# A change to a kernel

A Trainium2 kernel in Tile. Each change is traced through the code before it is run; then its result is given, and at the end why.

## The inputs

From the reference program:

~~~python
D_MODEL = 1024
BATCH = 1
SEQ = 1024
DEPTH = 1
MEM_LEN = 256
D_S5 = D_MODEL
S5_CH_PER_GROUP = 16
S5_GROUPS = D_S5 // S5_CH_PER_GROUP
S5_STATE = 64
D_M2 = 2 * D_MODEL
M2_HEADDIM = 64
M2_HEADS = D_M2 // M2_HEADDIM
M2_GROUPS = 4
M2_STATE = 128
M2_CONV = 4
M2_CHUNK = 128
D_XBC = D_M2 + 2 * M2_GROUPS * M2_STATE
XA_HEADS = 4
XA_HEADDIM = 128
D_XA = XA_HEADS * XA_HEADDIM
N_BRANCH = 3
D_FF = 2816
FFN_CONV = 3
D_IN = D_S5 + D_M2 + D_XBC + M2_HEADS + D_XA + N_BRANCH * D_MODEL
EPS = 1e-6
kernel_name = "hybrid_s5_ssd_xattn_gated_merge_convffn"
~~~

The reference program's inputs, by name, type and shape:

~~~text
x: float32 [1, 1024, 1024]
mem: float32 [1, 256, 1024]
norm_mix: float32 [1, 1024]
w_in: float32 [1, 1024, 9760]
s5_lambda_re: float32 [1, 64, 64]
s5_lambda_im: float32 [1, 64, 64]
s5_log_dt: float32 [1, 64]
s5_b_re: float32 [1, 64, 64, 16]
s5_b_im: float32 [1, 64, 64, 16]
s5_c_re: float32 [1, 64, 16, 64]
s5_c_im: float32 [1, 64, 16, 64]
s5_d: float32 [1, 1024]
w_a_val: float32 [1, 1024, 1024]
w_a_gate: float32 [1, 1024, 1024]
m2_conv_w: float32 [1, 4, 3072]
m2_conv_b: float32 [1, 3072]
m2_dt_bias: float32 [1, 32]
m2_a_log: float32 [1, 32]
m2_d: float32 [1, 32]
m2_norm: float32 [1, 2048]
w_b: float32 [1, 2048, 1024]
norm_mem: float32 [1, 1024]
w_kv: float32 [1, 1024, 1024]
w_c: float32 [1, 512, 1024]
w_out: float32 [1, 1024, 1024]
norm_ffn: float32 [1, 1024]
w_up: float32 [1, 1024, 5632]
ffn_conv_w: float32 [1, 3, 5632]
ffn_conv_b: float32 [1, 5632]
w_down: float32 [1, 2816, 1024]
norm_final: float32 [1024]
~~~

## The kernel

This version passes the check below. Parts that the changes do not touch are left out, as marked.

~~~python
from collections import deque
from contextlib import ExitStack
import concourse.bass as bass
import concourse.tile as tile
from concourse import mybir
from concourse._compat import with_exitstack
F32 = mybir.dt.float32
F32R = mybir.dt.float32r
I32 = mybir.dt.int32
AF = mybir.ActivationFunctionType
ALU = mybir.AluOpType
AX = mybir.AxisListType
PSUM = bass.MemoryType.PSUM
DRAM = bass.MemoryType.DRAM
P = 128
T = 1024
D = 1024
HALF = 512
KD = D // P
MEM = 256
EPS = 1e-6
DFF = 2816
NFF = DFF // P
C_U, C_Z, C_X, C_DT, C_Q, C_G = 0, 1024, 3072, 6144, 6176, 6688
NCH = 8
GELU_C = 0.7978845608028654
LOG2E = 1.4426950408889634
MAGIC = 12582912.0
class InOrder:
    def __init__(self, tc, engine):
        self.tc, self.engine, self.on, self.prev = tc, engine, False, None
    def _put(self, r):
        if self.on and self.prev is not None:
            self.tc.add_manual_dep(r.ins, self.prev.name,
                                   mybir.DependencyInfo(mybir.DependencyClass.NoSync, mybir.DependencyReason.SCHED_ONLY),
                                   reason="order")
        self.prev = r.ins
    def __getattr__(self, name):
        f = getattr(self.engine, name)
        def put(*args, **kw):
            r = f(*args, **kw)
            self._put(r)
            return r
        return put
@with_exitstack
def hybrid_layer(ctx: ExitStack, tc: tile.TileContext, a: dict, out: bass.AP, dbg: dict):
    nc = tc.nc
    V, S, G, TE, SY = (InOrder(tc, e) for e in (nc.vector, nc.scalar, nc.gpsimd, nc.tensor, nc.sync))
    ctx.enter_context(nc.allow_non_contiguous_dma(reason="small parameter layouts"))
    x = a["x"][0]
    w_in = a["w_in"][0]
    def pool(name, bufs=1, side="left", space=None):
        kw = {} if space is None else {"space": space}
        if space is None:
            kw["reuse_waits"] = "tile"
            kw["side"] = side
        return tc.tile_pool(name=name, bufs=bufs, **kw)
    cp = ctx.enter_context(pool("const"))
    wp = ctx.enter_context(pool("weights"))
    ep = ctx.enter_context(pool("epi"))
    banks = ExitStack()
    ctx.callback(lambda: banks.close())
    def set_banks(name, n_g, n_s):
        nonlocal banks, pg, ps
        banks.close()
        banks = ExitStack()
        pg = banks.enter_context(pool("pg" + name, bufs=2, space=PSUM)) if n_g else None
        ps = banks.enter_context(pool("ps" + name, bufs=n_s, space=PSUM))
    pg = ps = None
    set_banks("0", 2, 4)
    dp = ctx.enter_context(pool("dram", space=DRAM))
    def dram(name, shape):
        return dp.tile(shape, F32, name=name)
    ident = cp.tile([P, P], F32, name="ident")
    tri = cp.tile([P, P], F32, name="tri")
    ones = cp.tile([P, P], F32, name="ones")
    G.memset(ones, 1.0)
    G.affine_select(out=ident, in_=ones, pattern=[[1, P]], compare_op=ALU.is_equal,
                    fill=0.0, base=0, channel_multiplier=-1)
    G.affine_select(out=tri, in_=ones, pattern=[[1, P]], compare_op=ALU.is_ge,
                    fill=0.0, base=0, channel_multiplier=-1)
    def tt(o, i0, i1, op, e=V):
        e.tensor_tensor(out=o, in0=i0, in1=i1, op=op)
    def ts(o, i0, s1, op0, s2=None, op1=None, e=V):
        if s2 is None:
            e.tensor_scalar(out=o, in0=i0, scalar1=s1, scalar2=None, op0=op0)
        else:
            e.tensor_scalar(out=o, in0=i0, scalar1=s1, scalar2=s2, op0=op0, op1=op1)
    def stt(o, i0, s, i1, op0, op1):
        V.scalar_tensor_tensor(out=o, in0=i0, scalar=s, in1=i1, op0=op0, op1=op1)
    def copy(o, i, scale=1.0):
        S.activation(out=o, in_=i, func=AF.Copy, scale=scale)
    def split_into(h, l, src, scale=None, e=V):
        copy(h, src, 1.0 if scale is None else scale)
        if scale is None:
            tt(l, src, h.bitcast(F32), ALU.subtract, e)
        else:
            stt(l, src, scale, h.bitcast(F32), ALU.mult, ALU.subtract)
    def bc(ap, n):
        return ap.unsqueeze(len(ap.shape)).to_broadcast(list(ap.shape) + [n])
    def rsqrt(dst, ss, n, scale, tp):
        v = tp.tile([P, n], F32, tag="rs_v", name="rs_v", bufs=2)
        w = tp.tile([P, n], F32, tag="rs_w", name="rs_w", bufs=2)
        yi = tp.tile([P, n], I32, tag="rs_i", name="rs_i", bufs=2)
# ... lines 105 to 127 left out
    RING, RAWS = 6, 3
    RATE_S5, RATE_ATT, RATE_SSD = 1.0, 2.0, 1.75
    SSD_LAG = (7, 1)
    S5_LAG = (2, 1.5, 2, 0.5, 2, 3.5)
    U_PLAIN, FF_PLAIN = 4, 3
    G_S5, G_ATT, G_SSD = range(0, 9), range(9, 13), range(13, 24)
    def win(c0, m=P):
        return ("p", "w_in", 0, KD, c0, m)
# ... lines 136 to 155 left out
    PRODS = {"P1": ("A11", "B11"), "P2": ("A12", "B21"), "P6": ("S2", "T2"), "P5": ("S1", "T1"),
             "P7": ("S3", "T3"), "P3": ("S4", "B22"), "P4": ("A22", "T4")}
    CUT, NK = [0, 4, 8, 11], NFF // 2
    NC = len(CUT) - 1
    D_POOL = {"S1", "S2", "S3", "S4"}
# ... lines 161 to 174 left out
    def w_raw():
# ... lines 176 to 186 left out
        t = wp.tile(shape, F32, tag="wr", name="wr", bufs=RAWS)
        SY.dma_start(out=t, in_=a[nm][0][r0:r0 + nk * P, c0:c0 + m].rearrange("(k p) c -> p k c", p=P))
        rawt[n, r] = t
    def raw(n, r):
        while (n, r) not in rawt:
            w_raw()
        return rawt[n, r]
    def w_ent():
# ... lines 195 to 197 left out
        if jb[0] == "w":
            if e == "A12":
                r1, r2 = raw(n, 0), raw(n, 1)
                sm = {k: wns[0].tile([P, 4, P], F32, tag="wS", name="wS", bufs=5) for k in ("S1", "S2", "S3", "S4")}
# ... lines 202 to 218 left out
        h = wp.tile(shape, F32R, tag="wh", name="wh", bufs=RING)
        l = wp.tile(shape, F32R, tag="wl", name="wl", bufs=RING)
        split_into(h, l, src, e=G if jobs[n] in on_pool else V)
        ready.append((n, e, h, l))
    def take(job, e, live=0):
        n, e_ = ents[pos["use"]]
        assert jobs[n] == job and e_ == e, (jobs[n], e_, job, e)
        while pos["ent"] < min(pos["use"] - live + RING, len(ents)):
            if jobs[ents[pos["ent"]][0]][0] == "w" and not wns:
                break
            w_ent()
        while pos["raw"] < min(pos["freed"] + RAWS, len(raw_list)):
            w_raw()
        pos["use"] += 1
        _, _, h, l = ready.pop(0)
        return h, l
# ... lines 235 to 238 left out
    def step():
        while side:
            try:
                n = next(side[0])
                return 1.0 if n is None else n
            except StopIteration:
                side.popleft()
        return 1.0
    def finish():
        while side:
            step()
    def delay(n, fn):
        late.append([n, fn])
    def tick():
        run = []
        for d in late:
            d[0] -= 1
        while late and late[0][0] <= 0:
            run.append(late.pop(0)[1])
        for fn in run:
            fn()
        pace["credit"] = min(pace["credit"] + pace["rate"], pace["rate"] + 0.5)
        while pace["credit"] > 0 and side:
            pace["credit"] -= step()
    def flush():
        while late:
            late.pop(0)[1]()
    def mm3(o, pairs, first=True, last=True, again=False):
        n = len(pairs)
        for i, (ah, al, bh, bl) in enumerate(pairs):
            TE.matmul(o, ah, bh, start=first and i == 0, stop=False, skip_group_check=again)
            TE.matmul(o, ah, bl, start=False, stop=False, skip_group_check=again)
            TE.matmul(o, al, bh, start=False, stop=last and i == n - 1, skip_group_check=again)
    def gemm_fm(job, mv, by_rows=False):
        nk, m = job[3], job[5]
        ne = nk // 4
        es = [take(job, e, live=e) for e in range(ne)]
        o = pg.tile([P, T], F32, tag="g", name="g")
        for n in range(2 * ne):
            hf, e = (n % 2, n // 2) if by_rows else (n // ne, n % ne)
            h, l = es[e]
            mm3(o[0:m, hf * HALF:(hf + 1) * HALF], [(h[:, k, :], l[:, k, :]) + mv(4 * e + k, hf) for k in range(4)],
                first=e == 0, last=e == ne - 1)
            tick()
        return o
    def gemm_first(js, mv):
        es = [[take(jb, e, live=2 * n + e) for e in range(2)] for n, jb in enumerate(js)]
        os_ = []
        for n in range(len(js)):
            os_.append(pg.tile([P, T], F32, tag="g", name="g") if n < 2 else
                       [ps.tile([P, HALF], F32, tag="s", name="g3") for hf in range(2)])
        for hf in range(2):
            for o, ws in zip(os_, es):
                for e, (h, l) in enumerate(ws):
                    mm3(o[hf] if isinstance(o, list) else o[:, hf * HALF:(hf + 1) * HALF],
                        [(h[:, k, :], l[:, k, :]) + mv(4 * e + k, hf) for k in range(4)], first=e == 0, last=e == 1)
                    tick()
        return os_
    def gemm_halves(job, mv, epi):
        nk, m = job[3], job[5]
        es = [take(job, e, live=e) for e in range(nk // 4)]
        for hf in range(2):
            o = pg.tile([P, HALF], F32, tag="gh", name="gh")
            for e, (h, l) in enumerate(es):
                mm3(o[0:m], [(h[:, k, :], l[:, k, :]) + mv(4 * e + k, hf) for k in range(4)],
                    first=e == 0, last=e == len(es) - 1)
                tick()
            epi(slice(hf * HALF, (hf + 1) * HALF), o[0:m])
    def wino_run(pairs, ops, epi, last=None):
        def prod(o, job, e, op, first):
            h, l = take(job, e)
            bh, bl = ops[op]
            mm3(o, [(h[:, k, :], l[:, k, :], bh[:, k, :], bl[:, k, :]) for k in range(4)], first=first, again=not first)
            tick()
        def sc():
            return wns[0].tile([P, HALF], F32, tag="sc", name="sc", bufs=3)
        lo, hi = slice(0, HALF), slice(HALF, T)
        TE.on = True
        for n, jb in enumerate(("w", p) for p in pairs):
            A, B, C, E = (ps.tile([P, HALF], F32, tag="s", name="w" + k) for k in "ABCE")
            s1, s2 = sc(), sc()
            keep = last is not None and n == len(pairs) - 1
            ua, ub = ((ep if keep else wns[0]).tile([P, T], F32, tag="ev" if keep else "uu", name=u, bufs=4)
                      for u in ("ua", "ub"))
            prod(A, jb, "A11", "B11", True)
            copy(s1, A)
            prod(B, jb, "A12", "B21", True)
            tt(ua[:, lo], s1, B, ALU.add)
            prod(C, jb, "S1", "T1", True)
            copy(ub[:, hi], C)
            prod(A, jb, "S2", "T2", False)
            copy(s2, A)
            prod(E, jb, "A22", "T4", True)
            copy(ub[:, lo], E)
            prod(C, jb, "S4", "B22", False)
            tt(ua[:, hi], s2, C, ALU.add)
            prod(A, jb, "S3", "T3", False)
            tt(ub[:, hi], ub[:, hi], A, ALU.add)
            tt(ub[:, lo], ub[:, lo], A, ALU.add)
            if keep:
                last.append((n, ua, ub))
            else:
                epi(n, ua, ub)
        TE.on = False
    def wino_prep(b0, b1, t12, t3, t4, tmp, spill=None):
        for k in range(4):
            e1, e2, e3 = tmp(), tmp(), tmp()
            b11, b12, b21, b22 = e1[:, 0:HALF], e1[:, HALF:T], e2[:, 0:HALF], e2[:, HALF:T]
            t1, t2 = e3[:, 0:HALF], e3[:, HALF:T]
            for o, (h, l), kk in ((b11, b0, k), (b12, b1, k), (b21, b0, 4 + k), (b22, b1, 4 + k)):
                tt(o, h[:, kk, :].bitcast(F32), l[:, kk, :].bitcast(F32), ALU.add, G if kk < 4 else V)
            if spill is not None:
                SY.dma_start(out=spill[k], in_=b12)
            tt(t1, b12, b11, ALU.subtract)
# ... lines 353 to 359 left out
    def wino_ops(b0, b1, t12, t3):
        def part(t, i):
            return tuple(x[:, 4 * i:4 * i + 4, :] for x in t)
        return {"B11": part(b0, 0), "B21": part(b0, 1), "T4": part(b1, 0), "B22": part(b1, 1),
                "T1": part(t12, 0), "T2": part(t12, 1), "T3": t3}
    def open_wn(es, side="left"):
        wns.append(es.enter_context(pool("wn", side=side)))
        es.callback(wns.clear)
    def stash4():
        t = [ep.tile([P, T], F32, tag="ev", name="t4", bufs=4) for _ in range(2)]
        return [t[k // 2][:, k % 2 * HALF:(k % 2 + 1) * HALF] for k in range(4)]
    def uu_tmp():
        return wns[0].tile([P, T], F32, tag="uu", name="uut", bufs=4)
    def gain_row(v, gp):
        t = gp if isinstance(gp, bass.AP) else gp.tile([P, D], F32, tag="gain", name="gain")
        SY.dma_start(out=t, in_=v.partition_broadcast(P))
        return t
    def norm_x(xt, gain, hp_, bufs):
        ss = cp.tile([P, 1], F32, tag="nss", name="nss", bufs=2)
        rs = cp.tile([P, 1], F32, tag="nrs", name="nrs", bufs=2)
        hx = hp_.tile([P, D], F32, tag="ev", name="hx", bufs=bufs)
        S.activation(out=hx, in_=xt, func=AF.Square, accum_out=ss)
        rsqrt(rs, ss, 1, 1.0 / D, cp)
        if gain is None:
            ts(hx, xt, rs, ALU.mult)
        else:
            stt(hx, xt, rs, gain, ALU.mult, ALU.mult)
        return hx
    def norm_T(hx, dh, dl):
        for kq in range(2):
            pt = ps.tile([P, 4, P], F32, tag="s", name="pt")
            for k in range(4):
                TE.transpose(pt[:, k, :], hx[:, (kq * 4 + k) * P:(kq * 4 + k + 1) * P], ident)
            split_into(dh[:, kq * 4:kq * 4 + 4, :], dl[:, kq * 4:kq * 4 + 4, :], pt)
    def hl_tile(pl, shape, bufs, tag="hl"):
        h = pl.tile(shape, F32R, tag=tag + "H", name=tag + "H", bufs=bufs)
        l = pl.tile(shape, F32R, tag=tag + "L", name=tag + "L", bufs=bufs)
        return h, l
    stage_a = ExitStack()
    hp = stage_a.enter_context(pool("hT", side="right"))
    hB = [hl_tile(hp, [P, KD, HALF], 2) for _ in range(2)]
    s5e = ExitStack()
    s5p = s5e.enter_context(pool("s5p"))
    a1 = ExitStack()
    open_wn(a1)
    htp = a1.enter_context(pool("hTw", side="right"))
    t12 = hl_tile(htp, [P, KD, HALF], 1, "t12")
    t3 = hl_tile(htp, [P, 4, HALF], 1, "t3")
    gmix = wns[0].tile([P, D], F32, tag="gm", name="gmix")
    xts = [(ep if i < 4 else wns[0]).tile([P, D], F32, tag="ev" if i < 4 else "uu", name="xt", bufs=4) for i in range(8)]
# ... lines 410 to 415 left out
    sqd = pg.tile([P, T], F32, tag="g", name="sqd")
    dgs = wns[0].tile([P, 4, P], F32, tag="sc", name="dgs", bufs=3)
    def x_sq(i, ss, c):
        S.activation(out=sqd, in_=xts[i], func=AF.Square, accum_out=ss[:, c:c + 1])
    def x_rs(n):
        return (cp.tile([P, n], F32, tag="nss" + t, name="nss" + t, bufs=2) for t in "01")
    def x_T(i):
        hf, ii = divmod(i, 4)
        o = slice(ii * P, ii * P + P)
        for kq in range(2):
            pt = ps.tile([P, 4, P], F32, tag="s", name="pt")
            for k in range(4):
                xk = xts[i][:, (kq * 4 + k) * P:(kq * 4 + k + 1) * P]
                if hf == 0:
                    TE.matmul(pt[:, k, :], xk, dgs[:, ii, :], start=True, stop=True)
                else:
                    TE.transpose(pt[:, k, :], xk, ident)
            split_into(hB[hf][0][:, kq * 4:kq * 4 + 4, o], hB[hf][1][:, kq * 4:kq * 4 + 4, o], pt)
    for e in (V, S, G, TE):
        e.on = True
    for b in range(2):
        ss, rs = x_rs(2)
# ... lines 438 to 448 left out
    for e in (V, S, G, TE):
        e.on = False
    ss, rs = x_rs(4)
    for i in range(4):
# ... lines 453 to 457 left out
    def mv_h(k, hf):
        return hB[hf][0][:, k, :], hB[hf][1][:, k, :]
    def columns(name, rows):
        n = sum(r.shape[0] for r in rows)
        st = ep.tile([P, P], F32, tag="ev", name="colst", bufs=4)
        o = 0
        for r in rows:
            SY.dma_start(out=st[o:o + r.shape[0], :], in_=r)
            o += r.shape[0]
        pt = ps.tile([P, P], F32, tag="s", name="colps")
        TE.transpose(pt[:, 0:n], st[0:n, :], ident[0:n, 0:n])
        t = cp.tile([P, n], F32, name=name)
        V.tensor_copy(t, pt[:, 0:n])
        return t
    def chan(v):
        return v.rearrange("(m p) -> m p", p=P)
    colsA = columns("colsA", [chan(a["m2_conv_w"][0][j]) for j in range(4)] + [chan(a["m2_conv_b"][0])])
    halfA = cp.tile([P, 120], F32, name="halfA")
# ... lines 476 to 494 left out
    def cmul(o_r, o_i, ar_, ai_, br_, bi_, t1, t2, e=V):
        tt(t1, ar_, br_, ALU.mult, e)
        tt(t2, ai_, bi_, ALU.mult, e)
        tt(o_r, t1, t2, ALU.subtract, e)
        tt(t1, ar_, bi_, ALU.mult, e)
        tt(t2, ai_, br_, ALU.mult, e)
        tt(o_i, t1, t2, ALU.add, e)
    NP = 32
    keep = s5p.tile([P, 9 + 14, NP], F32, name="s5keep")
    fr, fi, ar, ai, a2r, a2i, a4r, a4i, r8 = (keep[:, i, :] for i in range(9))
    er, ei = keep[:, 9:16, :], keep[:, 16:23, :]
    dk = s5p.tile([32, NP], F32, name="s5dk")
    def s5_params():
        st0 = ep.tile([NP, 3 * P + 34], F32, tag="ev", name="s5stg", bufs=4)
# ... lines 509 to 517 left out
        pt = ps.tile([P, 4, 32], F32, tag="s", name="s5pt")
# ... lines 519 to 522 left out
        scr = ep.tile([P, 30, NP], F32, tag="ev", name="s5scr", bufs=4)
        it = iter(range(30))
        def small():
            return scr[:, next(it), :]
# ... lines 527 to 571 left out
        def unit(c_, s_):
            tt(t1, c_, c_, ALU.mult)
            tt(t2, s_, s_, ALU.mult)
            tt(t1, t1, t2, ALU.add)
            ts(t1, t1, -0.5, ALU.mult, 1.5, ALU.add)
            tt(c_, c_, t1, ALU.mult)
            tt(s_, s_, t1, ALU.mult)
# ... lines 579 to 615 left out
    def s5_work():
        with ExitStack() as es:
            sp = es.enter_context(pool("s5"))
            Tz = sp.tile([P, 16, NCH, 16], F32, name="s5T")
            G.memset(Tz, 0.0)
            bd = sp.tile([P, 2, NCH, 2, 16], F32, name="s5bd")
            G.memset(bd, 0.0)
            Hr = sp.tile([P, 8, P], F32, name="s5Hr")
            Hi = sp.tile([P, 8, P], F32, name="s5Hi")
# ... lines 625 to 628 left out
            def wt():
                return sp.tile([P, 4, P], F32, tag="w", name="s5w", bufs=5)
            def wv(n):
                return wt().rearrange("p j c -> p (j c)")[:, 0:8 * n].rearrange("p (j c) -> p j c", j=8)
            def fl(t, s0, n):
                return t.rearrange("p j s k -> p j (s k)")[:, :, s0 * 16:(s0 + n) * 16]
            def loads(q):
                jj = slice(8 * q, 8 * q + 8)
                braw = sp.tile([P, 2, 8, 16], F32, tag="braw", name="s5b")
                craw = ep.tile([P, 2, 2, 64], F32, tag="ev", name="s5c", bufs=4)
# ... lines 639 to 644 left out
                U = sp.tile([P, 16, P], F32, tag="U", name="s5U", bufs=2)
# ... lines 646 to 648 left out
            def powmul(tr, ti, jj, d0, s0, n, pr_, pi_):
                m = n * 16
                cmul(fl(tr, d0, n), fl(ti, d0, n), bc(pr_[:, jj], m), bc(pi_[:, jj], m),
                     fl(tr, s0, n), fl(ti, s0, n), wv(m), wv(m))
            def b_maps(jj, braw):
                BAr = sp.tile([P, 8, 8, 16], F32, tag="BAr", name="s5BAr")
                BAi = sp.tile([P, 8, 8, 16], F32, tag="BAi", name="s5BAi")
# ... lines 656 to 666 left out
            def c_transpose(craw):
                cps = ps.tile([P, 2, 8, 16], F32, tag="s", name="s5cps")
                for ri in range(2):
                    TE.transpose(cps[:, ri].rearrange("p j k -> p (j k)"),
                                 craw[:, ri].rearrange("p g c -> p (g c)"), ident)
                return cps
            def c_maps(jj, cps):
                CAr = sp.tile([P, 8, 9, 16], F32, tag="CAr", name="s5CAr")
                CAi = sp.tile([P, 8, 9, 16], F32, tag="CAi", name="s5CAi")
                V.tensor_copy(CAr[:, :, 0, :], cps[:, 0])
                V.tensor_copy(CAi[:, :, 0, :], cps[:, 1])
                powmul(CAr, CAi, jj, 1, 0, 1, ar, ai)
                powmul(CAr, CAi, jj, 2, 0, 2, a2r, a2i)
                powmul(CAr, CAi, jj, 4, 0, 4, a4r, a4i)
                powmul(CAr, CAi, jj, 8, 4, 1, a4r, a4i)
                return CAr, CAi
            def b_transpose(BA):
                BT = []
                for src, nm in zip(BA, ("BTr", "BTi")):
                    dst = sp.tile([P, 8, P], F32, tag=nm, name="s5" + nm)
                    for hh in range(2):
                        bps = ps.tile([P, 4, P], F32, tag="s", name="s5bps")
                        for j in range(4):
                            TE.transpose(bps[:, j, :], fl(src, 0, 8)[:, hh * 4 + j, :], ident)
                        copy(dst[:, hh * 4:hh * 4 + 4, :], bps)
                    BT.append(dst)
                return BT
            def lag_maps(q, CA):
                ksq = kS[q % 2]
                for hh in range(2):
                    kps = ps.tile([32, 4, P], F32, tag="s", name="s5kps")
# ... lines 698 to 702 left out
                    KT = wt()[0:32]
                    copy(KT, kps)
                    dg = sp.tile([32, 4, 16], F32, tag="dg", name="s5dg")
# ... lines 706 to 713 left out
            def phases(jj):
                Rr = sp.tile([P, 8, P], F32, tag="Rr", name="s5Rr")
                Ri = sp.tile([P, 8, P], F32, tag="Ri", name="s5Ri")
                G.memset(Rr[:, :, 0:1], 1.0)
                G.memset(Ri[:, :, 0:1], 0.0)
                return Rr, Ri
            def double(R, jj, ks):
                Rr, Ri = R
                tmp = ep.tile([P, 2, 8, 64], F32, tag="ev", name="s5ph", bufs=4)
                for k in ks:
                    n = 1 << k
                    cmul(Rr[:, :, n:2 * n], Ri[:, :, n:2 * n], bc(er[:, k, jj], n), bc(ei[:, k, jj], n),
                         Rr[:, :, 0:n], Ri[:, :, 0:n], tmp[:, 0, :, 0:n], tmp[:, 1, :, 0:n], G)
            def sums(hh, BT, U):
                s_ = []
                for nm, bt in zip(("s5sr", "s5si"), BT):
                    o = ps.tile([P, 4, P], F32, tag="s", name=nm)
                    for j in range(4):
                        jx = hh * 4 + j
                        for g2 in range(2):
                            pp = slice(g2 * 64, (g2 + 1) * 64)
                            TE.matmul(o[pp, j, :], bt[:, jx, pp], U[:, 2 * jx + g2, :], start=True, stop=True)
                    s_.append(o)
                return s_
# ... lines 738 to 753 left out
            def back(hh, R, W):
                hs = slice(hh * 4, hh * 4 + 4)
                (Rr, Ri), (Wr, Wi) = R, W
                n = P - 1
                c1, c2, c3, c4 = (wt()[:, :, 0:n] for _ in range(4))
                tt(c1, Wr[:, hs, 0:n], Rr[:, hs, 0:n], ALU.mult)
                tt(c2, Wi[:, hs, 0:n], Ri[:, hs, 0:n], ALU.mult)
                tt(Hr[:, hs, 1:P], c1, c2, ALU.subtract)
                tt(c3, Wr[:, hs, 0:n], Ri[:, hs, 0:n], ALU.mult)
                stt(c4, Wi[:, hs, 0:n], -1.0, Rr[:, hs, 0:n], ALU.mult, ALU.mult)
                tt(Hi[:, hs, 1:P], c4, c3, ALU.subtract)
            def outputs(hh, U, CA):
                yps = [ps.tile([P, 4, P], F32, tag="s", name="s5yp") for _ in range(2)]
                for j in range(4):
                    jx = hh * 4 + j
                    for g2 in range(2):
                        g = 2 * jx + g2
                        TE.matmul(yps[g2][:, j, :], Tz[:, g].rearrange("p t k -> p (t k)"), U[:, g, :],
                                  start=True, stop=False)
                    for cm, hm, last in ((CA[0], Hr, False), (CA[1], Hi, True)):
                        for g2 in range(2):
                            pp = slice(g2 * 64, (g2 + 1) * 64)
                            TE.matmul(yps[g2][:, j, :], fl(cm, 1, 8)[pp, jx, :], hm[pp, jx, :],
                                      start=False, stop=last)
                return yps
            def gelu(q, hh, yps):
                Y = sp.tile([P, 4, 2, P], F32, tag="Y", name="s5Y")
                for g2, yp in enumerate(yps):
                    e1 = Y[:, :, g2, :]
                    S.activation(out=e1, in_=yp, func=AF.Square)
                    ts(e1, e1, 0.044715, ALU.mult, 1.0, ALU.add)
                    tt(e1, e1, yp, ALU.mult)
                    S.activation(out=e1, in_=e1, func=AF.Tanh, scale=GELU_C)
                    stt(e1, e1, 1.0, yp, ALU.add, ALU.mult)
                return Y
            def y_store(q, hh, Y):
                gb = 16 * q + 8 * hh
                for t in range(8):
                    SY.dma_start(out=yv[:, gb:gb + 8, t, :],
                                 in_=Y[t * 16:(t + 1) * 16].rearrange("p j g c -> p (j g) c"))
            old = None
            nl = loads(0)
            yield
            for q in range(5):
# ... lines 798 to 801 left out
                if q < 4:
                    U, braw, craw = nl
                    BA = b_maps(jj, braw)
                    R = phases(jj)
# ... lines 806 to 814 left out
                if q < 4:
                    BT = b_transpose(BA)
                    double(R, jj, [6])
                    CA = c_maps(jj, cps)
# ... lines 819 to 834 left out
                W = [sp.tile([P, 8, P], F32, tag=t_, name="s5W") for t_ in ("BAr", "BAi")]
# ... lines 836 to 841 left out
    id16 = cp.tile([32, 16], F32, name="id16")
    tt(id16, ident[0:32, 0:16], ident[0:32, 16:32], ALU.add)
    def u_out(m, *os_):
        ut = ep.tile([P, NCH, P], F32, tag="ev", name="ut", bufs=4)
        n = P // len(os_)
        for i, o in enumerate(os_):
            copy(ut[:, :, i * n:(i + 1) * n], o.rearrange("p (c s) -> p s c", s=8))
        S.dma_start(out=uS[m * P:(m + 1) * P], in_=ut)
    def xc_store(m, t):
        g, sl = divmod(m, 4) if m < 16 else (m - 16, 4) if m < 20 else (m - 20, 5)
        if m >= 24:
            g, sl = (m - 24) // 4, 6 + m % 4
        SY.dma_start(out=xcS[g, :, :, sl, :].rearrange("c p t -> p c t"),
                     in_=t.rearrange("p (c t) -> p c t", t=P))
    def x_out(m, o):
        v = ep.tile([P, T], F32, tag="ev", name="xv", bufs=4)
        t = ep.tile([P, T], F32, tag="ev", name="xt", bufs=4)
        S.activation(out=v, in_=o, func=AF.Identity, scale=halfA[:, 72 + m:73 + m], bias=halfA[:, 96 + m:97 + m])
        for s in (1, 2, 3):
            c = (3 - s) * 24 + m
            stt(v[:, s:T], o[:, 0:T - s], halfA[:, c:c + 1], v[:, s:T], ALU.mult, ALU.add)
        S.activation(out=t, in_=v, func=AF.Tanh)
        stt(v, t, 1.0, v, ALU.add, ALU.mult)
        xc_store(m, v)
    def z_out(m, o):
        z = ep.tile([P, T], F32, tag="ev", name="zs", bufs=4)
        S.activation(out=z, in_=o, func=AF.Tanh, scale=0.5)
        stt(z, z, 1.0, o, ALU.add, ALU.mult)
        xc_store(24 + m, z)
# ... lines 871 to 882 left out
    def a1_epi(n, ua, ub):
        for (t, m), u in zip(a1_outs[n], (ua, ub)):
            out_fn[t](m, u)
    def mem_work():
        hxs = []
        for i in range(2):
            xt = ep.tile([P, D], F32, tag="ev", name="mt", bufs=4)
            SY.dma_start(out=xt, in_=a["mem"][0][i * P:(i + 1) * P, :])
            hxs.append(norm_x(xt, None, ep, 4))
        yield
        for kq in range(2):
            mt = ep.tile([P, 4, MEM], F32, tag="ev", name="memT", bufs=4)
            for k2 in range(2):
                pt = ps.tile([P, 2, MEM], F32, tag="s", name="pt")
# ... lines 897 to 903 left out
            SY.dma_start(out=memS[:, kq * 4:kq * 4 + 4, :], in_=mt)
        yield
    side.extend([s5_params(), mem_work()])
    pace.update(rate=0.2, credit=0.0)
    set_banks("1", 0, 8)
    a1_last = []
    wino_run(a1_pairs, wino_ops(hB[0], hB[1], t12, t3), a1_epi, a1_last)
    finish()
    for k in range(4):
        b12 = wns[0].tile([P, HALF], F32, tag="wS", name="b12", bufs=5)
        SY.dma_start(out=b12, in_=hbS[k])
        split_into(hB[1][0][:, k, :], hB[1][1][:, k, :], b12)
    a1.close()
    def gate_tile(m):
        t = ep.tile([P, T], F32, tag="ev", name="gt", bufs=4)
        gemm_halves(win(C_G + m * P), mv_h, lambda s, o: S.activation(out=t[:, s], in_=o, func=AF.Tanh, scale=0.5))
        SY.dma_start(out=gS[m // 8, m % 8], in_=t)
    set_banks("2", 1, 6)
    TE.on = SY.on = S.on = True
    s5 = s5_work()
    next(s5)
    a1_epi(*a1_last[0])
    side.append(s5)
    pace.update(rate=RATE_S5, credit=0.0)
    for m in range(4):
        t = ep.tile([P, T], F32, tag="ev", name="qt", bufs=4)
        gemm_halves(win(C_Q + m * P), mv_h, lambda s, o: copy(t[:, s], o))
        SY.dma_start(out=qS[m], in_=t)
    for m in G_S5:
        if m == G_S5[-1]:
            finish()
        gate_tile(m)
    s5e.close()
    S.on = False
    pace["rate"] = 0.0
    def att_work(tp, qT):
        w_kv = a["w_kv"][0]
        scale = 128 ** -0.5
        mh = tp.tile([P, KD, MEM], F32R, name="memH")
        ml = tp.tile([P, KD, MEM], F32R, name="memL")
        for k in range(0, KD, 4):
            r = ep.tile([P, 4, MEM], F32, tag="ev", name="mr", bufs=4)
            SY.dma_start(out=r, in_=memS[:, k:k + 4, :])
            split_into(mh[:, k:k + 4, :], ml[:, k:k + 4, :], r)
        for m in range(4):
            SY.dma_start(out=qT[:, m, :], in_=qS[m])
        yield
        kT = tp.tile([P, 4, MEM], F32, name="kT")
        v = tp.tile([P, 2, 4, P], F32, name="vtok")
        vTs = []
        def v_tok(m, vT):
            vp = ps.tile([P, 2, P], F32, tag="s", name="vps")
            for kt in range(2):
                TE.transpose(vp[:, kt, :], vT[:, kt * P:(kt + 1) * P], ident)
            V.tensor_copy(v[:, :, m, :], vp)
        for m in range(8):
            o = ps.tile([P, MEM], F32, tag="s", name="kvps")
            ws = [take(("p", "w_kv", 0, KD, m * P, P), e, live=e) for e in range(2)]
            mm3(o, [(ws[k // 4][0][:, k % 4, :], ws[k // 4][1][:, k % 4, :], mh[:, k, :], ml[:, k, :])
                    for k in range(KD)])
            if m < 4:
                copy(kT[:, m, :], o)
            else:
                vT = tp.tile([P, MEM], F32, tag="vT", name="vT", bufs=2)
# ... lines 968 to 973 left out
        def scores(h, u):
            sc = ps.tile([P, 2, MEM], F32, tag="s", name="sc")
            mx = tp.tile([P, 2], F32, tag="mx", name="mx", bufs=3)
            sm = tp.tile([P, 2], F32, tag="sm", name="sm", bufs=3)
            pr = tp.tile([P, 2, MEM], F32, tag="pr", name="pr", bufs=4)
# ... lines 979 to 990 left out
        def probs_T(pr, pT, i2):
            tp_ = ps.tile([P, 2, 2, P], F32, tag="s", name="ptps")
            for kt in range(2):
                for i in range(2):
                    TE.transpose(tp_[:, kt, i, :], pr[:, i, kt * P:(kt + 1) * P], ident)
            copy(pT[:, :, i2 * 2:i2 * 2 + 2, :], tp_)
        def values(h, hf, pT):
            o = ps.tile([P, HALF], F32, tag="s", name="pvps")
            for kt in range(2):
                TE.matmul(o, v[:, kt, h, :], pT[:, kt].rearrange("p i t -> p (i t)"),
                          start=kt == 0, stop=kt == 1)
            at = tp.tile([P, HALF], F32, tag="at", name="at", bufs=2)
            copy(at, o)
            SY.dma_start(out=atS[h * P:(h + 1) * P, hf * HALF:(hf + 1) * HALF], in_=at)
        units = [(h, u) for h in range(4) for u in range(4)]
        prs, pts = {}, {}
        for n in range(len(units) + 4):
            if n < len(units):
                prs[n] = scores(*units[n])
            if 0 <= n - 2 < len(units):
                h, u = units[n - 2]
                if u % 2 == 0:
                    pts[h, u // 2] = tp.tile([P, 2, 4, P], F32, tag="pT", name="pT", bufs=2)
# ... lines 1014 to 1018 left out
    ssd = ExitStack()
    ds0 = ssd.enter_context(pool("ssd0", side="right"))
    NC32 = [P, NCH, 32]
    acc = ds0.tile([P, T], F32, name="acc")
    G.memset(acc, 0.0)
    def bias_row(v, nm):
        t = ds0.tile([P, 32], F32, name=nm)
        SY.dma_start(out=t, in_=v.partition_broadcast(P))
        return t
    dtb = bias_row(a["m2_dt_bias"][0], "dtb")
    alog = bias_row(a["m2_a_log"][0], "alog")
    dcol = ds0.tile([P, 16], F32, name="dcol")
# ... lines 1031 to 1033 left out
    sdt = ds0.tile(NC32, F32, name="sdt")
    atok = ds0.tile(NC32, F32, name="atok")
    sds = ds0.tile(NC32, F32, name="sds")
    sdec = ds0.tile(NC32, F32, name="sdec")
    def bch(ap):
        return ap.unsqueeze(1).to_broadcast([P, NCH, 32])
    def dt_work(dT, q_):
        if True:
            na = q_.tile([P, 32], F32, name="na")
            ex = q_.tile([P, 5, 32], F32, name="ex")
            exp_small(na, alog, [ex[:, i, :] for i in range(5)])
            ts(na, na, -1.0, ALU.mult)
            dp_ = ps.tile(NC32, F32, tag="s", name="dtps")
            for c in range(NCH):
                TE.transpose(dp_[:, c, :], dT[:, c * P:(c + 1) * P], ident[0:32, 0:32])
            vv, e, z, z2, q = (q_.tile(NC32, F32, name=f"dt{i}") for i in range(5))
# ... lines 1050 to 1066 left out
            cu = ps.tile(NC32, F32, tag="s", name="cups")
            TE.matmul(cu, tri, dA, start=True, stop=True)
            V.tensor_copy(atok, cu)
            la = ps.tile(NC32, F32, tag="s", name="laps")
# ... lines 1071 to 1074 left out
            aTs = q_.tile([32, NCH, P], F32, name="aTs")
            for c4 in range(0, NCH, 4):
                aT = ps.tile([32, 4, P], F32, tag="s", name="aTps")
# ... lines 1078 to 1083 left out
    with ExitStack() as es:
        tp = es.enter_context(pool("att"))
        qT = tp.tile([P, 4, T], F32, name="qT")
        att = att_work(tp, qT)
        next(att)
        dT = tp.tile([32, T], F32, name="dtT")
# ... lines 1090 to 1096 left out
        for m in G_ATT[1:]:
            gate_tile(m)
            if m == G_ATT[1]:
                next(dtw, None)
        finish()
    def ssd_work():
        steps = [(g, c) for g in range(4) for c in range(NCH)]
        def loads(g, c):
            xc = dsp.tile([P, 10, P], F32, tag="xc", name="xc", bufs=5)
            SY.dma_start(out=xc, in_=xcS[g, c])
            seg = dsp.tile([P, 8, P], F32, tag="seg", name="seg", bufs=5)
            SY.dma_start(out=seg, in_=aD[c, 8 * g:8 * g + 8, :].partition_broadcast(P))
            ea = dsp.tile([P, 4, P], F32, tag="ea", name="ea", bufs=5)
            for h2 in range(2):
                SY.dma_start(out=ea[h2 * 64:(h2 + 1) * 64],
                             in_=eD[c].rearrange("(m h) t -> h m t", h=2)[h2, g * 4:g * 4 + 4].partition_broadcast(64))
            return xc, seg, ea
        def prep(g, c, xc, seg):
# ... lines 1115 to 1117 left out
            xp = ps.tile([P, 8, 64], F32, tag="s", name="xp")
            for j in range(4):
                TE.transpose(xp[:, 2 * j:2 * j + 2, :].rearrange("p h d -> p (h d)"), xs[j], ident)
            bp = ps.tile([P, 2, P], F32, tag="s", name="bp")
            TE.transpose(bp[:, 0, :], Bf, ident)
            TE.matmul(bp[:, 1, :], Bf, Cf, start=True, stop=True)
            xdt = dsp.tile([P, 8, 64], F32, tag="xdt", name="xdt", bufs=3)
            xdd = dsp.tile([P, 8, 64], F32, tag="xdd", name="xdd", bufs=3)
            Bt = dsp.tile([P, P], F32, tag="Bt", name="Bt", bufs=3)
            cbm = dsp.tile([P, P], F32, tag="cbm", name="cbm", bufs=2)
# ... lines 1128 to 1141 left out
        for n, (g, c) in enumerate(steps):
# ... lines 1143 to 1151 left out
            yd = ps.tile([P, 4, P], F32, tag="s", name="yd")
            if c > 0:
                yo = ps.tile([P, 4, P], F32, tag="s", name="yo")
# ... lines 1155 to 1160 left out
            if c < NCH - 1:
                st_ = ps.tile([P, 8, 64], F32, tag="s", name="st")
                TE.matmul(st_, Bt, xdd, start=True, stop=True)
                Hn = dsp.tile([P, 8, 64], F32, tag="Hs", name="Hs", bufs=2)
# ... lines 1165 to 1169 left out
            y = dsp.tile([P, 4, P], F32, tag="y", name="y", bufs=2)
# ... lines 1171 to 1177 left out
            sq = dsp.tile([P, 4, P], F32, tag="sq", name="sq")
# ... lines 1179 to 1185 left out
    def load_chunk(src, pl, bufs, scale=None, cols=None, perm=False):
        h, l = hl_tile(pl, [P, 4, T], bufs)
        for k in range(4):
            raw = ep.tile([P, T], F32, tag="ev", name="ck", bufs=4)
            SY.dma_start(out=raw, in_=src[k * P:(k + 1) * P])
            hv, lv, rv = h[:, k, :], l[:, k, :], raw[:, :]
            if perm:
                hv = hv.rearrange("p (c t) -> p c t", t=8)
                lv = lv.rearrange("p (c t) -> p c t", t=8)
                rv = rv.rearrange("p (t c) -> p c t", t=8)
            split_into(hv, lv, rv, scale if cols is None else cols[:, k:k + 1])
        return h, l
    ssd1 = ExitStack()
    dsp = ssd1.enter_context(pool("ssd"))
    side.append(ssd_work())
    pace["rate"] = RATE_SSD
    for m in G_SSD:
        if m == G_SSD[-1]:
            finish()
            ssd1.close()
            cps = ExitStack()
            cpl = cps.enter_context(pool("cp0"))
            ch = load_chunk(atS, cpl, 1)
        gate_tile(m)
    sst = ps.tile([P, 8], F32, tag="s", name="sst")
    for i in range(8):
        TE.matmul(sst[:, i:i + 1], acc[:, i * P:(i + 1) * P], ones[:, 0:1], start=True, stop=True)
    ssb = cp.tile([P, 8], F32, name="ssb")
# ... lines 1214 to 1216 left out
    set_banks("3", 2, 4)
    TE.on = SY.on = False
    h2s = ExitStack()
    h2p = h2s.enter_context(pool("h2", side="right"))
    mgs = ExitStack()
    mgp = mgs.enter_context(pool("mg", side="right"))
    wb = ExitStack()
    wbp = wb.enter_context(pool("wb"))
    mg = mgp.tile([P, KD, T], F32, tag="m32", name="mg")
    def mv_c(chunks):
        def f(k, hf):
            h, l = chunks[k // 4]
            return h[:, k % 4, hf * HALF:(hf + 1) * HALF], l[:, k % 4, hf * HALF:(hf + 1) * HALF]
        return f
    def gate_in(b, m):
        t = ep.tile([P, T], F32, tag="ev", name="gi", bufs=4)
        SY.dma_start(out=t, in_=gS[b, m])
        return t
    for m in range(KD):
        if m == 2:
            invb = wbp.tile([P, T], F32, name="invb")
            ivt = wbp.tile([P, 8], F32, name="ivt")
            rsqrt(ivt, ssb, 8, 1.0 / 2048, cp)
        if m == 4:
            for hf in range(2):
                ib = ps.tile([P, 4, P], F32, tag="s", name="ib")
                for i in range(4):
                    dgi = wbp.tile([P, P], F32, tag="dgi", name="dgi", bufs=4)
# ... lines 1245 to 1252 left out
    for m in range(KD):
        gt = gate_in(0, m)
        og = gemm_fm(("p", "w_a_gate", 0, KD, m * P, P), mv_c(cg), m == 0)
        sg = ep.tile([P, T], F32, tag="ev", name="sg", bufs=4)
        S.activation(out=sg, in_=og, func=AF.Tanh, scale=0.5)
# ... lines 1258 to 1277 left out
    wo = ExitStack()
    wop = wo.enter_context(pool("wo"))
    gffn = gain_row(a["norm_ffn"][0], wop)
    mhl.append(hl_tile(h2p, [P, KD, HALF], 2))
    for k in range(KD):
        split_into(mhl[1][0][:, k, :], mhl[1][1][:, k, :], mg[:, k, HALF:T], 0.5)
    x1 = mgp.tile([P, 8, D], F32, tag="m32", name="x1")
    for i in range(8):
        SY.dma_start(out=x1[:, i, :], in_=x[i * P:(i + 1) * P, :])
    sq4 = wop.tile([P, 8, 4], F32, name="sq4")
    h2 = [None, None]
    for nq in range(4):
        ws = [take(("o", nq, kk), e, live=2 * kk + e) for kk in range(2) for e in range(2)]
        for i in range(8):
# ... lines 1292 to 1294 left out
            o = ps.tile([P, 256], F32, tag="s", name="wops")
# ... lines 1296 to 1304 left out
            if nq == 3 and i % 2:
# ... lines 1306 to 1308 left out
                for n in range(2):
                    hx = ep.tile([P, D], F32, tag="ev", name="hx", bufs=4)
# ... lines 1311 to 1316 left out
    def mv_2(k, hf):
        h, l = h2[hf]
        return h[:, k, :], l[:, k, :]
    ff = ExitStack()
    t3p = ff.enter_context(pool("t3p", side="right"))
    open_wn(ff, "right")
    t12 = hl_tile(h2p, [P, KD, HALF], 2)
    t3 = hl_tile(t3p, [P, 4, HALF], 1, "t3")
    def ff_conv(m, o):
        v = ep.tile([P, T], F32, tag="ev", name="fv", bufs=4)
        S.activation(out=v, in_=o, func=AF.Identity, scale=colsB[:, m:m + 1], bias=colsB[:, 44 + m:45 + m])
        for s in (1, 2):
            c = (2 - s) * 44 + m
            stt(v[:, s:T], o[:, 0:T - s], colsC[:, c:c + 1], v[:, s:T], ALU.mult, ALU.add)
        return v
    def ff_a(j, oa):
        va = ff_conv(j, oa)
        S.activation(out=va, in_=va, func=AF.Silu)
        return va
    def ff_b(j, va, ob):
        vb = ff_conv(NFF + j, ob)
        tt(va, va, vb, ALU.mult)
        SY.dma_start(out=aS[j * P:(j + 1) * P, :], in_=va)
    def ff_epi(n, ua, ub):
        ff_b(FF_PLAIN + n, ff_a(FF_PLAIN + n, ua), ub)
# ... lines 1342 to 1344 left out
    for j in range(FF_PLAIN):
        js = [("p", "w_up", 0, KD, m * P, P) for m in (j, NFF + j)]
        if j == 0:
            pace["rate"] = 0.0
            os_ = gemm_first(js, mv_2)
            pace["rate"] = 0.6
            S.on = True
            va = ff_a(j, os_[0])
            ff_b(j, va, os_[1])
# ... lines 1354 to 1356 left out
    finish()
    S.on = False
    pace["rate"] = 0.0
    for k in range(4):
# ... lines 1361 to 1366 left out
    set_banks("5", 0, 4)
    dap = ctx.enter_context(pool("da"))
    dps = [ctx.enter_context(pool(nm, side="right")) for nm in ("dw1", "dw2", "da1", "da2")]
    dxp = ctx.enter_context(pool("dx", side="right"))
    xfp = ctx.enter_context(pool("xf", side="right"))
    lo, hi = slice(0, HALF), slice(HALF, T)
    blk, dready = {}, deque()
    dpos = {"ent": 0, "use": 0}
    def d_load(k, b, halves=False):
        kk = k + NK * b
        rw = dps[b].tile([P, T], F32, tag="r", name=f"rw{b}", bufs=4)
        ra = dps[2 + b].tile([P, T], F32, tag="r", name=f"ra{b}", bufs=4)
# ... lines 1379 to 1389 left out
    def d_prep():
# ... lines 1391 to 1394 left out
        for nm, pl, tg, bufs in ((an, dap, "a", RING), (wn_, wp, "w", RING)):
            h = pl.tile([P, HALF], F32R, tag=tg + "h", name=tg + "h", bufs=bufs)
            l = pl.tile([P, HALF], F32R, tag=tg + "l", name=tg + "l", bufs=bufs)
# ... lines 1398 to 1400 left out
        def new(s, nm):
            blk[nm, k] = dxp.tile([P, HALF], F32, tag=s, name=s, bufs=4)
            return blk[nm, k]
        def inplace(nm, old, i0, i1, e=V):
            o = blk[old, k]
            tt(o, blk[i0, k], blk[i1, k], ALU.subtract, e)
            blk[nm, k] = o
# ... lines 1408 to 1422 left out
    def d_take(live=0):
        while dpos["ent"] < min(dpos["use"] - live + RING, len(dents)):
            d_prep()
        dpos["use"] += 1
        return dready.popleft()
    SY.on = True
    first = [(d_load(k, 0, True), d_load(k, 1, True)) for k in range(CUT[1])]
    for parts in [f[0] for f in first] + [f[1] for f in first]:
        for t in parts:
            SY.dma_start(out=t[0][0], in_=t[0][1])
    for f in first:
        for t in f[0] + f[1]:
            SY.dma_start(out=t[1][0], in_=t[1][1])
    S.on, S.prev = True, None
    for _ in first:
        d_prep()
    ff_epi(*ff_last[0])
    S.on = False
    gfin = gain_row(a["norm_final"], xfp)
    x1 = [xfp.tile([P, D], F32, name=f"x1f{i}") for i in range(8)]
    sq2 = xfp.tile([P, 8, 2], F32, name="sq2")
    def half_done(i, s):
        sq = ep.tile([P, HALF], F32, tag="ev", name="sq", bufs=4)
        xc = x1[i][:, s]
        S.activation(out=sq, in_=xc, func=AF.Square, accum_out=sq2[:, i, s.start // HALF:s.start // HALF + 1])
        tt(xc, xc, gfin[:, s], ALU.mult, G)
    def final_norm(i, n):
        ss = cp.tile([P, n], F32, tag="nss", name="nss", bufs=2)
        rs = cp.tile([P, n], F32, tag="nrs", name="nrs", bufs=2)
        tt(ss, sq2[:, i:i + n, 0], sq2[:, i:i + n, 1], ALU.add)
        rsqrt(rs, ss, n, 1.0 / D, cp)
        for q in range(n):
            if q % 2:
                copy(x1[i + q], x1[i + q], rs[:, q:q + 1])
            else:
                ts(x1[i + q], x1[i + q], rs[:, q:q + 1], ALU.mult)
            SY.dma_start(out=out[(i + q) * P:(i + q + 1) * P, :], in_=x1[i + q])
    DST = {"P1": ((0, lo),), "P2": ((0, lo),), "P6": ((0, hi),), "P5": ((4, hi),),
           "P7": ((4, lo), (4, hi)), "P3": ((0, hi),), "P4": ((4, lo),)}
    FIRST = {("P1", 0), ("P6", 0), ("P5", 0), ("P7", 0)}
    acc4 = [None, None]
    TE.on = True
    for p, c in prods:
        n = CUT[c + 1] - CUT[c]
# ... lines 1467 to 1469 left out
        if not more:
            acc4[tg] = [ps.tile([P, HALF], F32, tag=f"s{tg}", name=f"d{p}") for _ in range(4)]
        bank = acc4[tg]
        def part(i, k, r):
            ah, al, bh, bl = r
            mm3(bank[i], [(ah[:, i * P:(i + 1) * P], al[:, i * P:(i + 1) * P], bh, bl)],
                first=k == 0 and not more, last=k == n - 1, again=more)
        def done(i):
            for q, (i0, s) in enumerate(DST[p]):
                xc = x1[i0 + i][:, s]
                if (p, c) in FIRST and q == 0:
                    copy(xc, bank[i])
                else:
                    tt(xc, xc, bank[i], ALU.add)
# ... lines 1484 to 1499 left out
        if c == 1 and p in ("P1", "P6", "P7", "P4"):
            for i in range(2):
                i += 2 * ("P1", "P6", "P7", "P4").index(p)
                xr = ep.tile([P, D], F32, tag="ev", name="x1r", bufs=4)
# ... lines 1504 to 1511 left out
_INS = ["x", "mem", "norm_mix", "w_in", "s5_lambda_re", "s5_lambda_im", "s5_log_dt", "s5_b_re", "s5_b_im",
# ... lines 1513 to 1515 left out
def kernel(**inputs):
    import numpy as _np
    import concourse.bacc as _bacc
    from concourse.bass_utils import run_bass_kernel_spmd as _run
    nc = _bacc.Bacc("TRN2", target_bir_lowering=False, num_devices=1)
    arrays, args = {}, {}
    for name in _INS:
        v = _np.ascontiguousarray(inputs[name])
        arrays[f"in_{name}"] = v
        args[name] = nc.dram_tensor(f"in_{name}", v.shape, mybir.dt.from_np(v.dtype), kind="ExternalInput").ap()
    out = nc.dram_tensor("out", (1, T, D), F32, kind="ExternalOutput").ap()
# ... lines 1527 to 1531 left out
~~~

## The check

Each version is built for the chip and then run in the instruction-level simulator with its race detector on. The run must end, and the outputs must be finite and agree with the reference within bounds. A version can fail by a data race, a semaphore race, a deadlock, NaN or inf, wrong values, a read of memory that it has not written, or a refusal by the build. The simulator fills memory that was never written with NaN and refuses most reads of bytes that still belong to an earlier tile. Tile gives a tile its slot at its first write; tiles of one tag take their slots in the order in which the code first writes them, while other ready work may be reordered; a deadlock over slots is found when the kernel is built.

## Change 1, to the kernel above

~~~diff
--- before.py
+++ after.py
@@ -61,12 +61,13 @@
     banks = ExitStack()
     ctx.callback(lambda: banks.close())
     def set_banks(name, n_g, n_s):
-        nonlocal banks, pg, ps
+        nonlocal banks, pg, ps, ps2
         banks.close()
         banks = ExitStack()
         pg = banks.enter_context(pool("pg" + name, bufs=2, space=PSUM)) if n_g else None
-        ps = banks.enter_context(pool("ps" + name, bufs=n_s, space=PSUM))
-    pg = ps = None
+        ps2 = None if n_s < 8 else [banks.enter_context(pool(f"p{n}" + name, bufs=4, space=PSUM)) for n in range(2)]
+        ps = ps2[0] if ps2 else banks.enter_context(pool("ps" + name, bufs=n_s, space=PSUM))
+    pg = ps = ps2 = None
     set_banks("0", 2, 4)
     dp = ctx.enter_context(pool("dram", space=DRAM))
     def dram(name, shape):
@@ -315,7 +316,7 @@
         lo, hi = slice(0, HALF), slice(HALF, T)
         TE.on = True
         for n, jb in enumerate(("w", p) for p in pairs):
-            A, B, C, E = (ps.tile([P, HALF], F32, tag="s", name="w" + k) for k in "ABCE")
+            A, B, C, E = (ps2[(n + 1) % 2].tile([P, HALF], F32, tag="s", name="w" + k) for k in "ABCE")
             s1, s2 = sc(), sc()
             keep = last is not None and n == len(pairs) - 1
             ua, ub = ((ep if keep else wns[0]).tile([P, T], F32, tag="ev" if keep else "uu", name=u, bufs=4)
@@ -931,10 +932,10 @@
         SY.dma_start(out=qS[m], in_=t)
     for m in G_S5:
         if m == G_S5[-1]:
+            S.on = False
             finish()
         gate_tile(m)
     s5e.close()
-    S.on = False
     pace["rate"] = 0.0
     def att_work(tp, qT):
         w_kv = a["w_kv"][0]
~~~

### Trace

1. Hunks in order.
- Hunk 1, `set_banks`: new name `ps2`. For `n_s >= 8` it opens two PSUM pools, `p0<name>` and `p1<name>`, with `bufs=4` each, and sets `ps = ps2[0]`. For smaller `n_s`, `ps2` is None and `ps` is as before.
- Hunk 2, `wino_run`: `A, B, C, E` (tag "s", `[P, HALF]` fp32, one 2 KiB bank each) come from `ps2[(n + 1) % 2]`.
- Hunk 3: `S.on = False` moves from after `s5e.close()` to just before `finish()` at `m == G_S5[-1]`, m = 8. It touches only the order edges on ScalarE.

2. Is `ps2` a list at every `wino_run` call? The printed `set_banks` calls are ("0",2,4), ("1",0,8), ("2",1,6), ("3",2,4) and ("5",0,4). The first run follows `set_banks("1", 0, 8)`, so `ps2` is a list there. The second run, for the FFN, and its call "4" fall in lines 1361 to 1366, which are left out. The printed loop limits what it can use: A, B, C and E are live together, since A is last read after `S3/T3`. So the run needs at least four slots, and the value 8 is not printed. No failure follows from printed lines.

3. Space: two pools × 4 slots × one bank = 8 banks, with `pg` None because `n_g` is 0. The total equals the old `bufs=8`. Pool names "p01" and "p11" differ from "pg0", "ps0", "pg2" and "ps2".

4. Slots for the pairs. Pair 0 uses `ps2[1]`, pair 1 uses `ps2[0]`, pair 2 uses `ps2[1]`, and so on. Each pair fills all four slots of its pool, first written in the order A, B, C, E. Pair n+2's A takes a slot once a tile of pair n is released. The last readers are `tt(ua[:, lo], s1, B, ...)`, `copy(ub[:, lo], E)`, `tt(ua[:, hi], s2, C, ...)` and `tt(ub[:, lo], ub[:, lo], A, ...)`. All are traced in trip n and need nothing from trip n+2. `epi(n, ua, ub)` reads SBUF tiles only.

5. Accumulation: each tile begins with `prod(..., True)`, so `start=first and i == 0` is set on its first matmul. The Trainium skill, "PSUM — Partial Sum Buffer", states that such a matmul clears the written-bits of its own bank only. A `[P, 512]` fp32 tile is a whole bank, so the later `again=True` products add onto bits that no other tile's start clears. Moving between pools leaves the sums as they were.

6. Side work now shares `ps2[0]` under tag "s": `s5pt` in `s5_params`, and `pt` in `mem_work`. Can it starve an odd pair that needs all four slots? The credit is `min(credit + 0.2, 0.7)`, and a step runs while the credit is above 0. Tick 1 gives 0.2, one step runs, and the credit drops to -0.8 if the step costs 1.0. Steps then come about every five ticks, against seven ticks a pair. Ticks 1 to 7 belong to pair 0, which sits in `ps2[1]`, so `s5pt` written then has `ps2[0]` to itself. Later steps can land in odd pairs (ticks 8 to 14, 22 to 28).

7. The bad case is a side tile first written after E of an odd pair, at its tick 5 or 6, while A and C still await products. With `TE.on = True`, the side transpose stands ahead of `S4/B22` or `S3/T3` in the TensorE chain and needs a free slot. B's last reader, `tt(ua[:, lo], s1, B, ALU.add)`, was traced after tick 2 and depends only on `s1` and B, so B's slot frees. A second side tile in the same step (`k2` in `range(2)`) takes the slot of the first `pt` or of E. At tick 5, `copy(ub[:, lo], E)` is traced after the step, but `S.on` is False here, so no edge holds it behind side work.

8. The other case is a side tile written at ticks 1 to 3 of an odd pair and held across a `yield` until after E's first write. At E's write the pool holds A, C and the side tile, and B is released, which makes four with E. Two held side tiles would be needed to block. The printed `yield`s of `mem_work` lie outside the `kq` loop, so no `pt` crosses one. The yields of `s5_params` are left out; its one printed PSUM tile is `s5pt`.

9. Hunk 3. `_put` adds only `NoSync`, `SCHED_ONLY` edges. With `S.on` False, the rest of `s5_work` drained by `finish()` and `gate_tile(8)` lose these on ScalarE. Data edges remain: the Tanh into `t[:, s]` reads `o`, and `SY.dma_start(out=gS[...], in_=t)` reads `t`, both tracked per tile. Removing edges adds no cycle among explicit dependencies. First writes of `ev`, `w` and `Y` tiles keep code order per tag, so slot allocation does not invert. The `uS` stores through `S.dma_start` come from `u_out`, traced earlier and untouched.

10. Weighing: no fault is certain on the printed lines. The possible faults, by which is met first: `ps2` being None at the FFN run, then a slot deadlock in `ps2[0]` found at build. The riskiest new access is a side tile's first write into `ps2[0]` during an odd pair. The line `tt(ua[:, lo], s1, B, ALU.add)` closes it by releasing a bank early. The version is expected to pass.

Verdict before the run: it passes the check (chance of passing: 77 in 100).

### Result

The version passed the check.

## Why change 1 passed

A near version deadlocked:

~~~text
DeadlockException: Deadlock detected!
Tile dP1_17892 (needed by I-17932, InstMatmult from kernel.py::41) is waiting for a slot of tag 's0' of pool 'p05' (bufs=2); all of that tag's slots are held by dP1_17890, dP1_17891.
Tile ah_17938 (needed by I-17940, InstActivation from kernel.py::41) is waiting for a slot of tag 'ah' (without tag= or offset=, a tile's tag is its name) of pool 'da' (bufs=6); all of that tag's slots are held by ah_17836, ah_17844, ah_17852, ah_17860, ah_17894, ah_17910.
[cut]
~~~

From that version to this one:

~~~diff
--- before.py
+++ after.py
@@ -66,5 +66,5 @@
         banks = ExitStack()
         pg = banks.enter_context(pool("pg" + name, bufs=2, space=PSUM)) if n_g else None
-        ps2 = None if n_g else [banks.enter_context(pool(f"p{n}" + name, bufs=n_s // 2, space=PSUM)) for n in range(2)]
+        ps2 = None if n_s < 8 else [banks.enter_context(pool(f"p{n}" + name, bufs=4, space=PSUM)) for n in range(2)]
         ps = ps2[0] if ps2 else banks.enter_context(pool("ps" + name, bufs=n_s, space=PSUM))
     pg = ps = ps2 = None
~~~

The tightest place is `set_banks("5", 0, 4)`, not `wino_run`. The down projection makes `acc4[tg] = [ps.tile(..., tag=f"s{tg}", ...) for _ in range(4)]`, four one-bank tiles under one tag, and `ps` now becomes `ps2[0]` whenever `ps2` is a list.

The deciding rule comes from the code and the message: each tag gets `bufs` slots, and when all of that tag's slots are held, a tile waits at its first write until a holder of that tag is released.

The guard `None if n_s < 8` keeps it right. With `n_s` = 4 the stage gets the single pool with `bufs=n_s`, four slots for four tiles, as in the passing kernel. Only a call with 8 splits, into 2 × 4 banks; a pair needs A, C and E together at most.

The near version tested `n_g`, which is 0 in that call, and used `bufs=n_s // 2`. That is the message's pool 'p05' with bufs=2 and tag 's0'. `dP1_17890` and `dP1_17891` hold both slots and `dP1_17892` waits. The holders are likely read by `done` only after the third bank's matmuls; that loop is left out. The wait on 'ah' likely follows, since those six tiles feed stalled matmuls.

That deadlock arose while building, so no program resulted. This version on a chip: not run.

The trace in hindsight. The forecast was right, but no step traced the guard to `acc4`; step 2 only listed ("5",0,4). Step 1 (`ps` as before for smaller `n_s`) and steps 3, 4 and 9 carried it.

False words:
- Step 2, "needs at least four slots": B's last read is traced before C's first write, so the four are never all needed together and the peak is three (A, C, E). Step 6, "needs all four slots", is false for the same reason.
- Step 7, "depends only on `s1` and B": it is also `ua`'s first write and needs a "uu" or "ev" slot.
- Step 7, "tick 5 or 6, while A and C still await": at tick 6 only A does.
- Step 8, "ticks 1 to 3": E is product 5, so 1 to 4.

Steps 2, 6 and 8 rested on left-out lines. The pass settles both doubts of step 10.

To carry over. When a helper that opens PSUM pools gains a branch that splits or resizes them, evaluate the branch at every call of the helper. For each stage, compare the resulting `bufs` with the number of tiles of one tag that must be live together.
